# Hybrid SSD and attention layer with top-two routing over sixteen experts

A Trainium2 kernel in Tile, and a series of changes to it. Each change is traced through the code, then its result is given.

The kernel projects 512 tokens, runs a state-space branch and an attention branch, merges them through w_o, and then routes each token to two of sixteen experts. Large products split every F32 operand into a high and a low F32R part and accumulate three matmuls per tile in PSUM. Most of SBUF is cut once into the FM and RM chunk pools, PSUM into eight bank tiles, and a chunk or bank is reused as soon as its earlier user has been traced; the dependency tracking then supplies the waits. For the experts, ranks from selb become one-hot matrices, matmuls with aux turn those into token indices and gate weights in bix, and an indirect DMA gathers the rows from h2d. moed first receives ALPHA times x1, and each expert adds its weighted result to it by an accumulating scatter, while `in_order` pins the traced order on the named engines.

## The inputs

The reference program's inputs, by name, type and shape:

~~~text
x: float32 [1, 512, 1024]
c: float32 [1, 1024]
w_mod: float32 [1, 1024, 6144]
b_mod: float32 [1, 6144]
w_in: float32 [1, 1024, 6680]
conv_w: float32 [1, 4, 2048]
conv_b: float32 [1, 2048]
dt_bias: float32 [1, 16]
a_log: float32 [1, 16]
d_skip: float32 [1, 16]
ssd_norm_w: float32 [1, 1024]
forget_b: float32 [1, 8]
w_ssd_o: float32 [1, 1024, 1024]
w_att_o: float32 [1, 512, 1024]
w_o: float32 [1, 1024, 1024]
ln1_g: float32 [1, 1024]
ln1_b: float32 [1, 1024]
w_router_group: float32 [1, 1024, 4]
b_router_group: float32 [1, 4]
w_router_expert: float32 [1, 1024, 16]
b_router_expert: float32 [1, 16]
w_gate: float32 [1, 16, 1024, 512]
w_up: float32 [1, 16, 1024, 512]
w_down: float32 [1, 16, 512, 1024]
ln2_g: float32 [1, 1024]
ln2_b: float32 [1, 1024]
~~~

## The kernel

This version passes the check below. Parts that the changes do not touch are left out, as marked.

~~~python
from contextlib import ExitStack, contextmanager
import concourse.bass as bass
import concourse.tile as tile
from concourse import mybir
from concourse.bass import ds
from concourse.masks import make_identity
from concourse._compat import with_exitstack
F32 = mybir.dt.float32
F32R = mybir.dt.float32r
BF16 = mybir.dt.bfloat16
I32 = mybir.dt.int32
AF = mybir.ActivationFunctionType
ALU = mybir.AluOpType
AX = mybir.AxisListType
P = 128
S = 512
D = 1024
NT = S // P
KT = D // P
FF = 512
NE = 16
ALPHA = 2.0 ** 0.25
EPS = 1e-5
NEG = -1.0e30
BIG = 32768.0
UNIT = 512
EVAC = 400
LA, SA = 1, 2
W3 = 4
XS = 3
S0, S1, S2 = 2, 4, 6
AHEAD = [6] * 13
class Chunk:
    def __init__(self, mem, tl, u0, n):
        self.mem, self.tl, self.u0, self.n = mem, tl, u0, n
        self.ap = mem.tiles[tl][:, u0 * UNIT:(u0 + n) * UNIT]
    def v(self, *dims):
        n = 1
        for d in dims:
            n *= d
        a = self.ap[:, :n]
        if len(dims) == 1:
            return a
        if len(dims) == 2:
            return a.rearrange("p (a b) -> p a b", b=dims[1])
        return a.rearrange("p (a b c) -> p a b c", b=dims[1], c=dims[2])
    def free(self):
        self.mem.free(self)
class Mem:
    def __init__(self, pool, name, n_units, dtype, per_tile=4):
        self.tiles, self.state, self.clock, self.name, self.kept, self.packed = [], [], 0, name, 0, False
        while n_units > 0:
            n = min(per_tile, n_units)
            self.tiles.append(pool.tile([P, n * UNIT], dtype, name=f"{name}{len(self.tiles)}"))
            self.state.append([0] * n)
            n_units -= n
    def room(self, n, reserve=0):
        if sum(x is not None for st in self.state for x in st) < n + reserve:
            return False
        return any(None not in st[u:u + n] for st in self.state for u in range(0, len(st) - n + 1, n))
    def alloc(self, n):
        best = None
        for t, st in enumerate(self.state):
            for u in range(0, len(st) - n + 1, n):
                run = st[u:u + n]
                if None in run:
                    continue
                key = (n < 4 and t < self.kept, self.packed and None not in st, max(run), t, u)
                if best is None or key < best:
                    best = key
        if best is None:
            raise RuntimeError(f"{self.name}: no room for {n} units: {self.state}")
        t, u = best[-2:]
        for i in range(u, u + n):
            self.state[t][i] = None
        return Chunk(self, t, u, n)
    def free(self, ch):
        self.clock += 1
        for i in range(ch.u0, ch.u0 + ch.n):
            assert self.state[ch.tl][i] is None
            self.state[ch.tl][i] = self.clock
class Banks:
    def __init__(self, tiles):
        self.tiles, self.i = tiles, 0
    def get(self):
        self.i += 1
        return self.tiles[(self.i - 1) % len(self.tiles)]
@with_exitstack
def hybrid_layer(ctx: ExitStack, tc: tile.TileContext, A, out, dump=None):
    nc = tc.nc
    def dbg(name, ap):
        if dump is not None and name in dump:
            nc.sync.dma_start(dump[name], ap)
    cp = ctx.enter_context(tc.tile_pool(name="cp", bufs=1))
    psp = ctx.enter_context(tc.tile_pool(name="psp", bufs=1, space=bass.MemoryType.PSUM))
    banks = [psp.tile([P, 512], F32, name=f"bank{i}") for i in range(8)]
    mm = Banks(banks[0:3])
    tr = Banks(banks[3:5])
    sc = Banks(banks[5:8])
    FM = Mem(cp, "fm", 46, F32)
    RM = Mem(cp, "rm", 48, F32R)
# ... lines 102 to 106 left out
    def row_bcast(src, n, off=0):
        return bass.AP(tensor=src.tensor, offset=src.offset + off, ap=[[0, P], [1, n]])
    xts = []
    for i in range(NT):
        c_ = FM.alloc(2)
        nc.sync.dma_start(c_.v(D), x2[i * P:(i + 1) * P, :])
        xts.append(c_)
    rwc = FM.alloc(1)
    rw = rwc.ap[0:112, 0:P]
# ... lines 116 to 120 left out
    ident = cp.tile([P, P], F32, name="ident")
    make_identity(nc, ident)
    itf = cp.tile([P, P], F32, name="itf")
    nc.gpsimd.iota(itf, pattern=[[1, P]], base=0, channel_multiplier=0, allow_small_or_imprecise_dtypes=True)
    pcol = cp.tile([P, 1], F32, name="pcol")
    nc.gpsimd.iota(pcol, pattern=[[1, 1]], base=0, channel_multiplier=1, allow_small_or_imprecise_dtypes=True)
    tri = cp.tile([P, P], F32, name="tri")
    nc.vector.tensor_scalar(tri, itf, pcol, None, op0=ALU.is_ge)
    negm = cp.tile([P, P], F32, name="negm")
    nc.vector.tensor_scalar(negm, itf, pcol, NEG, op0=ALU.is_gt, op1=ALU.mult)
    ones = cp.tile([P, P], F32, name="ones")
    nc.vector.memset(ones, 1.0)
    epsc = cp.tile([P, 1], F32, name="epsc")
    nc.vector.memset(epsc, EPS)
    bias24 = cp.tile([P, 24], F32, name="bias24")
    nc.sync.dma_start(bias24[:, 0:16], row_bcast(A["dt_bias"], 16))
    nc.sync.dma_start(bias24[:, 16:24], row_bcast(A["forget_b"], 8))
    nega = cp.tile([P, 16], F32, name="nega")
    nc.sync.dma_start(nega, row_bcast(A["a_log"], 16))
    dsk = cp.tile([P, 8], F32, name="dsk")
# ... lines 141 to 148 left out
    nc.sync.dma_start(wdf[:, :, 16:24], w_in_k[:, :, 4624:4632])
    colp = tr.get()
    nc.tensor.transpose(colp[:, 0:112], rw, ident[0:112, 0:112])
    cols = cp.tile([P, 112], F32, name="cols")
# ... lines 153 to 155 left out
    ctan = cp.tile([P, KT], F32, name="ctan")
    nc.scalar.activation(ctan, cols[:, 0:8], AF.Tanh, scale=0.5)
    cact = cp.tile([P, KT], F32, name="cact")
    nc.vector.scalar_tensor_tensor(cact, ctan, 1.0, cols[:, 0:8], op0=ALU.add, op1=ALU.mult)
    nc.vector.tensor_scalar(cact, cact, 0.5, None, op0=ALU.mult)
    def ln_stats(src, name):
        st = cp.tile([P, 2, 6], F32, name=f"st_{name}")
        mv = cp.tile([P, 4], F32, name=f"mv_{name}")
        for hf in range(2):
            nc.vector.bn_stats(st[:, hf, :], src[:, hf * 512:(hf + 1) * 512])
        nc.vector.bn_aggr(mv[:, 0:2], st)
        nc.scalar.activation(mv[:, 2:3], mv[:, 1:2], AF.Sqrt, bias=epsc)
        nc.vector.reciprocal(mv[:, 2:3], mv[:, 2:3])
        return mv
# ... lines 170 to 174 left out
    def split(hi, lo, src):
        nc.scalar.copy(hi, src)
        nc.vector.tensor_tensor(lo, src, hi.bitcast(F32), op=ALU.subtract)
    class Stream:
        def __init__(self):
            self.raws, self.parts, self.raw_of = [], [], {}
            self.nload = self.nsplit = self.ntake = 0
            self.load_ahead, self.split_ahead = 3, 2
        def add(self, units, loads, parts):
            for n, part in enumerate(parts):
                self.parts.append((len(self.raws), n == len(parts) - 1) + part)
            self.raws.append((units, loads))
        def load(self, upto, must):
            while self.nload < len(self.raws) and self.nload <= upto:
                units, loads = self.raws[self.nload]
                if self.nload > must and not FM.room(units):
                    return
                raw = FM.alloc(units)
                loads(raw)
                self.raw_of[self.nload] = raw
                self.nload += 1
        def pump(self):
            pos = self.ntake
            while True:
                if self.nsplit < len(self.parts):
                    at = self.parts[self.nsplit][0]
                    self.load(at + self.load_ahead, at if self.nsplit <= pos else -1)
                if self.nsplit >= len(self.parts) or self.nsplit > pos + self.split_ahead:
                    return
                r, last, units, view, shape = self.parts[self.nsplit]
                if r >= self.nload or (self.nsplit > pos and not RM.room(2 * units)):
                    return
                hi = RM.alloc(units)
                if self.nsplit > pos and not RM.room(units):
                    hi.free()
                    return
                lo = RM.alloc(units)
                hv, lv = hi.v(*shape), lo.v(*shape)
                split(hv, lv, view(self.raw_of[r]))
                if last:
                    self.raw_of.pop(r).free()
                self.parts[self.nsplit] = (r, hi, lo, hv, lv)
                self.nsplit += 1
        def take(self):
            self.pump()
            self.ntake += 1
            r = self.parts[self.ntake - 1][1:]
            self.parts[self.ntake - 1] = (self.parts[self.ntake - 1][0],)
            return r
# ... lines 224 to 227 left out
        def loads(raw):
            r = raw.v(k_tiles, n * P)
            j = 0
            while j < n:
                m = 1
                while j + m < n and offs[j + m] == offs[j] + m * P:
                    m += 1
                nc.sync.dma_start(r[:, :, j * P:(j + m) * P], wk[:, :, offs[j]:offs[j] + m * P])
                j += m
        def view(j):
            return lambda raw: raw.v(k_tiles, n * P)[:, :, j * P:(j + 1) * P]
        u = k_tiles * P // UNIT
        ws.add(u * n, loads, [(u, view(j), (k_tiles, P)) for j in range(n)])
    def rows_of(w, k0, nk):
        return w.rearrange("(k p) n -> p k n", p=P)[:, k0:k0 + nk, :]
    def add_rows(w, k0, nk, n):
        def loads(raw):
            nc.sync.dma_start(raw.v(nk, n), rows_of(w, k0, nk))
        def view(t):
            return lambda raw: raw.v(2, D)[:, t, :]
        ws.add(4, loads, [(2, view(t), (D,)) for t in range(2)])
# ... lines 249 to 265 left out
    class Experts:
        def __init__(self, experts, raws, parts):
            self.src = []
            for wg_, wu_, wd_ in experts:
                for w in (wg_, wu_):
                    self.src += [(rows_of(w, k0, 4), 4, FF) for k0 in (0, 4)]
                self.src += [(rows_of(wd_, k0, 2), 2, D) for k0 in (0, 2)]
            self.raws, self.parts = raws, parts
            self.state = (0, 0, 0, 0)
        @property
        def state(self):
            return self.nload, self.nsplit, self.ntake, self.ndrop
        @state.setter
        def state(self, st):
            self.nload, self.nsplit, self.ntake, self.ndrop = st
        def load(self):
            while self.nload < len(self.src) and self.nload - self.nsplit // 2 < len(self.raws):
                src, nk, n = self.src[self.nload]
                nc.sync.dma_start(self.raws[self.nload % len(self.raws)].v(nk, n), src)
                self.nload += 1
        def pump(self, ahead):
            self.load()
            while self.nsplit < min(self.ntake + ahead, 2 * len(self.src), self.ndrop + len(self.parts),
                                    2 * self.nload):
                n = self.nsplit
                hi, lo = self.parts[n % len(self.parts)]
                split(hi, lo, self.raws[n // 2 % len(self.raws)].v(2, D)[:, n % 2, :])
                self.nsplit += 1
                self.load()
        def take(self, ahead):
            self.pump(1 + ahead)
            self.ntake += 1
            assert self.nsplit >= self.ntake, (self.state, len(self.raws), len(self.parts))
            return self.parts[(self.ntake - 1) % len(self.parts)]
        def drop(self):
            self.ndrop += 1
    ew = Experts([(wg_all[e], wu_all[e], wd_all[e]) for e in range(NE)], [], [])
    w_mod_k = w_mod.rearrange("(k p) n -> p k n", p=P)
    modc = cp.tile([P, 16], F32, name="modc")
# ... lines 305 to 318 left out
    def mm3(pt, whi, wlo, act, nk, ks=None):
        for k in ks if ks is not None else range(nk):
            ah, al = act[k]
            nc.tensor.matmul(pt, whi[:, k, :], ah.ap, start=(k == 0), stop=False)
            nc.tensor.matmul(pt, whi[:, k, :], al.ap, start=False, stop=False)
            nc.tensor.matmul(pt, wlo[:, k, :], ah.ap, start=False, stop=(k == nk - 1))
# ... lines 325 to 359 left out
    def proj(act, nk):
        hi, lo, hv, lv = ws.take()
        pt = mm.get()
        mm3(pt, hv, lv, act, nk)
        hi.free()
        lo.free()
        return pt
    hp = ExitStack()
    hp.enter_context(tc.high_priority(100000))
    wdr = cp.tile([P, KT, 48], F32R, name="wdr")
# ... lines 370 to 372 left out
    i2 = cp.tile([48, 24], F32, name="i2")
# ... lines 374 to 386 left out
    for nm in ("pre", "npre", "u", "s", "s2", "pl", "sp", "a24", "tot", "dtoe"):
        sm[nm] = cp.tile([P, NT, 24], F32, name=f"sm_{nm}")
# ... lines 389 to 413 left out
    r64 = cp.tile([P, NT, 64], F32, name="r64")
    nc.vector.memset(r64, 0.0)
    nc.vector.tensor_copy(r64[:, :, 0:24], cs)
    fo = cp.tile([P, 8], F32, name="fo")
# ... lines 418 to 437 left out
    self32 = cp.tile([64, 32], F32, name="self32")
    nc.vector.tensor_tensor(self32, ident[0:64, 0:32], ident[0:64, 32:64], op=ALU.add)
    selT = cp.tile([64, 24], F32R, name="selT")
# ... lines 441 to 468 left out
    def proj_in():
        return ready.pop(0) if ready else proj(hT, KT)
    for g in range(4):
# ... lines 472 to 534 left out
        for t in range(2):
            j = 2 * g + t
            Ms = []
            for hh in range(2):
# ... lines 539 to 541 left out
                M = FM.alloc(1)
# ... lines 543 to 550 left out
            E = FM.alloc(1)
# ... lines 552 to 601 left out
    for j in range(4):
# ... lines 603 to 613 left out
        mxs = cp.tile([P, 2, NT, 2], F32, name=f"mxs{j}")
        for hh in range(2):
# ... lines 616 to 622 left out
            for i in range(NT):
# ... lines 624 to 628 left out
                L = FM.alloc(1)
# ... lines 630 to 645 left out
                PT = FM.alloc(1)
# ... lines 647 to 663 left out
    wr = cp.tile([P, KT, 20], F32, name="wr")
    nc.sync.dma_start(wr[:, :, 0:4], A["w_router_group"][0].rearrange("(k p) n -> p k n", p=P))
    nc.sync.dma_start(wr[:, :, 4:20], A["w_router_expert"][0].rearrange("(k p) n -> p k n", p=P))
    br = cp.tile([P, 20], F32, name="br")
# ... lines 668 to 670 left out
    def mod_row(idx, plus, row, col=None):
        def piece(j):
# ... lines 673 to 675 left out
            bt = cp.tile([1, 256], F32, name=f"bt{idx}_{j}", tag="bt", bufs=2)
# ... lines 677 to 690 left out
    col2 = cp.tile([P, 2, KT], F32, name="col2")
# ... lines 692 to 695 left out
    def some():
        if todo:
            todo.pop(0)()
    ys = []
    for j in range(8):
        pt = proj(gT, KT)
        y = FM.alloc(1)
        nc.scalar.mul(y.ap, pt, 0.5)
        ys.append(y)
        some()
    for hi, lo in gT:
# ... lines 707 to 709 left out
    for j in range(4):
        hi, lo = RM.alloc(1), RM.alloc(1)
        nc.scalar.copy(hi.ap, oF[j].ap)
        nc.vector.tensor_tensor(lo.ap, oF[j].ap, hi.ap.bitcast(F32), op=ALU.subtract)
        oF[j].free()
        oT.append((hi, lo))
    ya = []
    for j in range(8):
        pt = proj(oT, 4)
        y = FM.alloc(1)
        nc.scalar.mul(y.ap, pt, 0.5)
        ya.append(y)
        some()
    for hi, lo in oT:
        hi.free()
        lo.free()
    mg = []
    for j in range(8):
        for y in (ys[j], ya[j]):
# ... lines 729 to 733 left out
        nc.vector.tensor_tensor(ys[j].ap, ys[j].ap, ya[j].ap, op=ALU.add)
        hi, lo = RM.alloc(1), RM.alloc(1)
        nc.scalar.copy(hi.ap, ys[j].ap)
        nc.vector.tensor_tensor(lo.ap, ys[j].ap, hi.ap.bitcast(F32), op=ALU.subtract)
        dbg(f"m{j}", ys[j].ap)
        ys[j].free()
        ya[j].free()
        mg.append((hi, lo))
    for hi, lo in hT:
        hi.free()
        lo.free()
    rtc = [FM.alloc(4), 0]
    def rtile(nm, shape, dt=F32):
        if dt is not F32:
            return cp.tile(shape, dt, name=f"rt_{nm}")
        n = 1
        for d in shape[1:]:
            n *= d
        a = rtc[0].ap[:, rtc[1]:rtc[1] + n]
        rtc[1] += -(-n // 2) * 2
        assert rtc[1] <= 4 * UNIT
        for ax_ in range(len(shape) - 1, 1, -1):
            a = a.rearrange("p (a b) -> p a b", b=shape[ax_]) if ax_ == len(shape) - 1 else \
                a.rearrange("p (a b) c -> p a b c", b=shape[ax_])
        return a
# ... lines 759 to 772 left out
    nc.vector.memset(bigb[:, 0:1], BIG / P)
    while todo:
        some()
    ln1c = FM.alloc(4)
    ln1g, ln1b = (ln1c.v(2, D)[:, t, :] for t in range(2))
    nc.sync.dma_start(ln1g, row_bcast(A["ln1_g"], D))
    nc.sync.dma_start(ln1b, row_bcast(A["ln1_b"], D))
    wo = [ws.take() for _ in range(KT)]
    xrc = [FM.alloc(4) for _ in range(2)]
    xrs = [c_.v(2, D)[:, t, :] for c_ in xrc for t in range(2)]
    for i in range(NT):
        nc.sync.dma_start(xrs[i], x2[i * P:(i + 1) * P, :])
    for _ in range(W3):
        ew.raws.append(FM.alloc(4))
    ew.load()
    lg = rtile("lg", [P, NT, 20])
    gm, m1c, m2c, tmx = (rtile(n, [P, NT]) for n in ("gm", "m1c", "m2c", "tmx"))
    tg, pen = rtile("tg", [P, NT, 4]), rtile("pen", [P, NT, 4])
    t16, em, oh1, oh2, rk = (rtile(n, [P, NT, 16]) for n in ("t16", "em", "oh1", "oh2", "rk"))
    selb = rtile("selb", [P, NT, 16], BF16)
    mm2 = Banks([banks[0], banks[1], banks[2], banks[5]])
    blg, brk = banks[6], banks[7]
    def first_max(mx, src, t, tm, dst=None):
        nc.vector.tensor_reduce(mx, src, axis=AX.X, op=ALU.max)
        nc.vector.scalar_tensor_tensor(t, src, mx, rev[:, 0:t.shape[-1]], op0=ALU.is_equal, op1=ALU.mult)
        nc.vector.tensor_reduce(tm, t, axis=AX.X, op=ALU.max)
        if dst is not None:
            nc.vector.tensor_scalar(dst, t, tm, None, op0=ALU.is_equal)
    def route(i):
        nc.vector.tensor_tensor(lg[:, i, :], blg[:, i * 20:(i + 1) * 20], br, op=ALU.add)
        tm = tmx[:, i:i + 1]
        first_max(gm[:, i:i + 1], lg[:, i, 0:4], tg[:, i, :], tm)
        nc.vector.tensor_scalar(pen[:, i, :], tg[:, i, :], tm, NEG, op0=ALU.not_equal, op1=ALU.mult)
        nc.vector.tensor_tensor(em[:, i, :].rearrange("p (g e) -> p g e", e=4),
                                lg[:, i, 4:20].rearrange("p (g e) -> p g e", e=4),
                                pen[:, i, :].unsqueeze(2).to_broadcast([P, 4, 4]), op=ALU.add)
        first_max(m1c[:, i:i + 1], em[:, i, :], t16[:, i, :], tm, oh1[:, i, :])
        nc.vector.scalar_tensor_tensor(em[:, i, :], oh1[:, i, :], 2.0 * NEG, em[:, i, :], op0=ALU.mult, op1=ALU.add)
        first_max(m2c[:, i:i + 1], em[:, i, :], t16[:, i, :], tm)
        nc.vector.scalar_tensor_tensor(selb[:, i, :], t16[:, i, :], tm, oh1[:, i, :], op0=ALU.is_equal, op1=ALU.add)
    def ranks(i):
        pr = brk[:, i * 16:(i + 1) * 16]
        for c in range(i):
            nc.tensor.matmul(pr, onesb, selb[:, c, :], start=(c == 0), stop=False)
        nc.tensor.matmul(pr, trisb, selb[:, i, :], start=(i == 0), stop=True)
        return nc.vector.scalar_tensor_tensor(rk[:, i, :], pr, 1.0, selb[:, i, :], op0=ALU.add, op1=ALU.mult)
    @contextmanager
    def in_order(engines):
        traced = nc.cur_bb.bb.instructions
        n, prev = len(traced), {}
        yield
        for ins in traced[n:]:
            if ins.engine in engines:
                if ins.engine in prev:
                    tc.add_manual_dep(ins, prev[ins.engine], mybir.DependencyInfo(
                        mybir.DependencyClass.NoSync, mybir.DependencyReason.DATA), reason="in_order")
                prev[ins.engine] = ins.name
    h2s, h2Ts, wps = [None] * NT, [None] * NT, [None] * NT
    def w_o(i):
        wps[i] = [mm2.get(), mm2.get()]
        tsl = slice(i * P, (i + 1) * P)
        for halves in ((0,), (1,)) if i == NT - 1 else ((0, 1),):
            for k in range(KT):
                mh, ml = mg[k]
                wh, wl = wo[k][0:2]
                for sta, mov in ((mh, wh), (mh, wl), (ml, wh)):
                    for hf in halves:
                        nc.tensor.matmul(wps[i][hf], sta.ap[:, tsl], mov.ap[:, hf * 512:(hf + 1) * 512],
                                         start=(k == 0 and sta is mh and mov is wh),
                                         stop=(k == KT - 1 and sta is ml))
    def norms(i):
        r, mv = xrs[i], cp.tile([P, 8], F32, name=f"mv_{i}")
        h2s[i], h2Ts[i] = FM.alloc(2), FM.alloc(2)
        h2, junk = h2s[i].v(D), h2Ts[i].v(D)
        for hf in range(2):
            hs = slice(hf * 512, (hf + 1) * 512)
            nc.vector.tensor_tensor(h2[:, hs], wps[i][hf], gt1[:, hs], op=ALU.mult)
        nc.vector.scalar_tensor_tensor(r, r, ALPHA, h2, op0=ALU.mult, op1=ALU.add, accum_out=mv[:, 0:1])
        for n, (dst, gain, bias, acc) in enumerate(((r, ln1g, ln1b, mv[:, 4:5]), (h2, sc2, sh2, None))):
            m_, v_ = mv[:, 4 * n + 1:4 * n + 2], mv[:, 4 * n + 2:4 * n + 3]
            nc.vector.tensor_scalar(m_, mv[:, 4 * n:4 * n + 1], -1.0 / D, None, op0=ALU.mult)
            nc.scalar.activation(junk, r, AF.Square, bias=m_, accum_out=v_)
            nc.scalar.activation(v_, v_, AF.Sqrt, bias=epsc, scale=1.0 / D)
            if dst is r:
                nc.vector.scalar_tensor_tensor(h2, r, m_, gain, op0=ALU.add, op1=ALU.mult)
            else:
                nc.vector.scalar_tensor_tensor(h2, r, m_, gain, op0=ALU.add, op1=ALU.mult)
            nc.vector.reciprocal(v_, v_)
            if acc is not None:
                nc.vector.scalar_tensor_tensor(dst, h2, v_, bias, op0=ALU.mult, op1=ALU.add, accum_out=acc)
            else:
                nc.vector.scalar_tensor_tensor(dst, h2, v_, bias, op0=ALU.mult, op1=ALU.add)
        nc.sync.dma_start(h2d[i * P:(i + 1) * P, :], h2)
    def logits(i):
        h2T, h2 = h2Ts[i].v(D), h2s[i].v(D)
        for hf in range(2):
            pt = tr.get()
            for k in range(4):
                nc.tensor.transpose(pt[:, k * P:(k + 1) * P], h2[:, (4 * hf + k) * P:(4 * hf + k + 1) * P], ident)
            nc.scalar.copy(h2T[:, hf * 512:(hf + 1) * 512], pt)
        h2s[i].free()
        for k in range(KT):
            nc.tensor.matmul(blg[:, i * 20:(i + 1) * 20], h2T[:, k * P:(k + 1) * P], wr[:, k, :],
                             start=(k == 0), stop=(k == KT - 1))
        h2Ts[i].free()
        keep_x1(i)
    def keep_x1(i):
        r = xrs[i]
        nc.scalar.mul(r, r, ALPHA)
        nc.sync.dma_start(moed[i * P:(i + 1) * P, :], r)
    def last(i, between):
        r = xrs[i]
        h2a, h2b = h2s[i] = FM.alloc(2), FM.alloc(2)
        h2Ts[i] = FM.alloc(2)
        t, h2, h2T = h2a.v(D), h2b.v(D), h2Ts[i].v(D)
        halves = [slice(hf * 512, (hf + 1) * 512) for hf in range(2)]
        st = cp.tile([P, 2, 6], F32, name="st_l")
        mv = cp.tile([P, 4], F32, name="mv_l")
        def stat():
            nc.vector.bn_aggr(mv[:, 0:2], st)
            nc.scalar.activation(mv[:, 2:3], mv[:, 1:2], AF.Sqrt, bias=epsc)
            nc.vector.reciprocal(mv[:, 2:3], mv[:, 2:3])
        for hf, hs in enumerate(halves):
            nc.vector.tensor_tensor(t[:, hs], wps[i][hf], gt1[:, hs], op=ALU.mult)
            nc.vector.scalar_tensor_tensor(r[:, hs], r[:, hs], ALPHA, t[:, hs], op0=ALU.mult, op1=ALU.add)
            nc.vector.bn_stats(st[:, hf, :], r[:, hs])
        stat()
        for hf, hs in enumerate(halves):
            nc.vector.scalar_tensor_tensor(r[:, hs], r[:, hs], mv[:, 0:1], ln1g[:, hs], op0=ALU.subtract, op1=ALU.mult)
            nc.vector.scalar_tensor_tensor(r[:, hs], r[:, hs], mv[:, 2:3], ln1b[:, hs], op0=ALU.mult, op1=ALU.add)
            nc.vector.bn_stats(st[:, hf, :], r[:, hs])
        stat()
        nc.vector.scalar_tensor_tensor(mv[:, 3:4], mv[:, 0:1], -1.0, mv[:, 2:3], op0=ALU.mult, op1=ALU.mult)
        for hf, hs in enumerate(halves):
            nc.scalar.activation(t[:, hs], r[:, hs], AF.Identity, bias=mv[:, 3:4], scale=mv[:, 2:3])
        for hf, hs in enumerate(halves):
            nc.vector.tensor_tensor(h2[:, hs], t[:, hs], sc2[:, hs], op=ALU.mult)
            nc.vector.tensor_tensor(h2[:, hs], h2[:, hs], sh2[:, hs], op=ALU.add)
        nc.sync.dma_start(h2d[i * P:(i + 1) * P, :], h2)
        for hf in range(2):
            pt = tr.get()
            for k in range(4 * hf, 4 * hf + 4):
                nc.tensor.transpose(pt[:, k % 4 * P:(k % 4 + 1) * P], t[:, k * P:(k + 1) * P], ident)
            for k in range(4 * hf, 4 * hf + 4):
                nc.scalar.activation(h2T[:, k * P:(k + 1) * P], pt[:, k % 4 * P:(k % 4 + 1) * P], AF.Identity,
                                     bias=col2[:, 1, k:k + 1], scale=col2[:, 0, k:k + 1])
        for k in range(KT):
            nc.tensor.matmul(blg[:, i * 20:(i + 1) * 20], h2T[:, k * P:(k + 1) * P], wr[:, k, :],
                             start=(k == 0), stop=(k == KT - 1))
        between()
        keep_x1(i)
        for c_ in (h2a, h2b, h2Ts[i]):
            c_.free()
    ET = mybir.EngineType
    bg, bua, bub, by0, by1 = banks[0], banks[1], banks[2], banks[5], banks[6]
    bix = banks[7]
    xTb, hTb, xgb, yob, sgs = [], [], [], [], []
    def setup_experts():
        for hi, lo in mg:
            hi.free()
            lo.free()
        for t in wo:
            t[0].free()
            t[1].free()
        for c_ in (gt1c, sc2c, sh2c):
            c_.free()
        RM.packed = FM.packed = True
        for _ in range(2):
            xTb.append((RM.alloc(2), RM.alloc(2)))
            hTb.append((RM.alloc(1), RM.alloc(1)))
        while RM.room(4):
            c_ = RM.alloc(4)
            ew.parts.append((c_.ap[:, 0:D], c_.ap[:, D:2 * D]))
        xgb.extend(FM.alloc(2) for _ in range(2))
        for c_ in xgb:
            nc.gpsimd.memset(c_.v(D), 0.0)
        yob.extend(FM.alloc(2) for _ in range(3))
        sgs.extend(FM.alloc(1) for _ in range(2))
        ew.raws.append(ln1c)
        ew.raws.append(xrc[1])
        ew.load()
    ohb = rtile("ohb", [P, 2, NT, P], BF16)
    ohx = rtile("ohx", [P, NT, P], BF16)
    rkx = rtile("rkx", [P, NT])
    ixs = [rtile(f"ix{t}", [P, 1], I32) for t in range(5)]
    gws = [rtile(f"gw{t}", [P, 1]) for t in range(5)]
    def onehots(oh, ranks):
        for c in range(NT):
            nc.vector.tensor_scalar(oh[:, c, :], itb, ranks[:, c:c + 1], None, op0=ALU.is_equal)
    def tokens(t, oh, xg, au, n0=0, n1=5):
        pi = bix[:, 64 + n0:64 + n1]
        nc.tensor.matmul(pi, onesb, bigb[:, n0:n1], start=True, stop=False)
        for c in range(NT):
            nc.tensor.matmul(pi, oh[:, c, :], au(c)[:, n0:n1], start=False, stop=(c == NT - 1))
        if n0 == 0:
            nc.vector.tensor_scalar(ixs[t], bix[:, 64:65], bix[:, 65:66], None, op0=ALU.add)
            nc.gpsimd.indirect_dma_start(out=xg.v(D), out_offset=None, in_=h2d[:, :],
                                         in_offset=bass.IndirectOffsetOnAxis(ap=ixs[t][:, 0:1], axis=0),
                                         bounds_check=S - 1, oob_is_err=False)
        if n1 == 5:
            nc.vector.tensor_reduce(gws[t], bix[:, 66:69], axis=AX.X, op=ALU.add)
    def base_tokens(e, n0=0, n1=5):
        tokens(e % 4, ohb[:, e % 2], xgb[e % 2], lambda c: aux[:, c, e, :], n0, n1)
    def x_split(xg, dst):
        hi, lo = dst
        for hf in range(2):
            pt = tr.get()
            for k in range(4):
                nc.tensor.transpose(pt[:, k * P:(k + 1) * P], xg.v(D)[:, (4 * hf + k) * P:(4 * hf + k + 1) * P], ident)
            sl = slice(hf * 512, (hf + 1) * 512)
            nc.scalar.copy(hi.v(D)[:, sl], pt)
            nc.vector.tensor_tensor(lo.v(D)[:, sl], pt, hi.v(D)[:, sl].bitcast(F32), op=ALU.subtract)
    def gates_of_all():
        ge = rtile("ge", [P, NT, 4])
        nc.vector.tensor_tensor(ge, lg[:, :, 0:4], gm.unsqueeze(2).to_broadcast([P, NT, 4]), op=ALU.subtract)
        nc.scalar.activation(ge, ge, AF.Exp)
        gp, ew, p1, p2 = (rtile(n, [P, NT]) for n in ("gp", "ew", "p1", "p2"))
        nc.vector.tensor_tensor(ew, m2c, m1c, op=ALU.subtract)
        nc.scalar.activation(ew, ew, AF.Exp)
        nc.vector.tensor_tensor(oh2, selb, oh1, op=ALU.subtract)
        nc.vector.tensor_reduce(gp, ge, axis=AX.X, op=ALU.add)
        nc.vector.scalar_tensor_tensor(p1, ew, 1.0, gp, op0=ALU.add, op1=ALU.mult)
        nc.vector.reciprocal(p1, p1)
        nc.vector.tensor_tensor(p2, p1, ew, op=ALU.mult)
        nc.vector.tensor_tensor(oh1, oh1, p1.unsqueeze(2).to_broadcast([P, NT, 16]), op=ALU.mult)
        nc.vector.tensor_tensor(oh2, oh2, p2.unsqueeze(2).to_broadcast([P, NT, 16]), op=ALU.mult)
        gates = rtile("gates", [P, NT, 16])
        nc.vector.tensor_tensor(gates, oh1, oh2, op=ALU.add)
        dbg("gates", gates)
        for t in range(3):
            nc.vector.tensor_copy(aux[:, :, :, 2 + t], gates)
            if t < 2:
                nc.vector.tensor_tensor(gates, gates, aux[:, :, :, 2 + t], op=ALU.subtract)
    MAXO = 4
    cnt = rtile("cnt", [P, 16])
    cnti = rtile("cnti", [P, 17], I32)
    ext = rtile("ext", [P, 2, 16])
    nov = rtile("nov", [P, 1])
    def counts():
        pc = bix[:, 72:88]
        for c in range(NT):
            nc.tensor.matmul(pc, onesb, selb[:, c, :], start=(c == 0), stop=(c == NT - 1))
        nc.vector.tensor_copy(cnt, pc)
        nc.vector.tensor_copy(cnti[:, 0:16], cnt)
        for b in range(2):
            nc.vector.tensor_scalar(ext[:, b, :], cnt, float((b + 2) * P) + 0.5, None, op0=ALU.is_gt)
        nc.vector.tensor_reduce(nov, ext, axis=AX.XY, op=ALU.add)
        nc.vector.tensor_copy(cnti[:, 16:17], nov)
        dbg("cnt", cnt)
    def start_experts():
        onehots(ohb[:, 0], rk[:, :, 0])
        base_tokens(0, 0, 2)
        counts()
        onehots(ohb[:, 1], rk[:, :, 1])
        ew.pump(S1)
        x_split(xgb[0], xTb[0])
        ew.pump(S2)
        base_tokens(1, 0, 2)
        gates_of_all()
        for e in range(2):
            base_tokens(e, 2, 5)
        onehots(ohb[:, 0], rk[:, :, 2])
    def between():
        route(2)
        for i in range(3):
            ranks(i)
    with in_order((ET.PE, ET.DVE, ET.Activation)):
        w_o(0)
        w_o(1)
        norms(0)
        logits(0)
        norms(1)
        w_o(2)
        route(0)
        logits(1)
        ew.raws.append(xrc[0])
        ew.load()
        norms(2)
        w_o(3)
        route(1)
        logits(2)
        last(3, between)
        setup_experts()
        ew.pump(S0)
        route(3)
        ranks(3)
        start_experts()
    class Ffn:
        def __init__(self, xT, hT_, sg, yo, ys_):
            self.xh, self.xl = xT[0].v(KT, P), xT[1].v(KT, P)
            self.hh, self.hl = hT_
            self.sg, self.yo, self.ys = sg, yo, ys_
        def pair(self, outs, k, wh, wl, first, last, sh, sl):
            for n, (sta, mov) in enumerate(((sh, wh), (sh, wl), (sl, wh))):
                for pt, cs_ in outs:
                    nc.tensor.matmul(pt, sta[:, k, :], mov[:, cs_], start=(first and n == 0), stop=(last and n == 2))
        def up(self, bank, kp, part, cs_):
            hv, lv = (p_.rearrange("p (a b) -> p a b", b=FF) for p_ in part)
            for t in range(2):
                k = 2 * kp + t
                self.pair([(bank, cs_)], k, hv[:, t, :], lv[:, t, :], k == 0, k == 7, self.xh, self.xl)
        def silu(self, bank):
            nc.scalar.activation(self.sg.ap, bank, AF.Silu)
        def hid(self, pu, pt):
            sg = self.sg
            for half in range(2):
                cs_ = slice(half * 256, half * 256 + 256)
                ins = nc.vector.tensor_tensor(sg.ap[:, cs_], sg.ap[:, cs_], pu[:, cs_], op=ALU.mult)
                for t in (2 * half, 2 * half + 1):
                    nc.tensor.transpose(pt[:, t * P:(t + 1) * P], sg.ap[:, t * P:(t + 1) * P], ident)
                nc.scalar.copy(self.hh.ap[:, cs_], pt[:, cs_])
                nc.vector.tensor_tensor(self.hl.ap[:, cs_], pt[:, cs_], self.hh.ap[:, cs_].bitcast(F32),
                                        op=ALU.subtract)
            return ins
        def down(self, kf, part):
            self.pair([(self.ys[0], slice(0, 512)), (self.ys[1], slice(512, 1024))], kf, part[0], part[1],
                      kf == 0, kf == 3, self.hh.v(4, P), self.hl.v(4, P))
        def add(self, t):
            yo = self.yo
            for hf, b in enumerate(self.ys):
                hs = slice(hf * 512, (hf + 1) * 512)
                nc.vector.scalar_tensor_tensor(yo.v(D)[:, hs], b, gws[t], gt2[:, hs], op0=ALU.mult, op1=ALU.mult)
            nc.gpsimd.indirect_dma_start(out=moed[:, :], out_offset=bass.IndirectOffsetOnAxis(ap=ixs[t][:, 0:1], axis=0),
                                         in_=yo.v(D), in_offset=None, bounds_check=S - 1, oob_is_err=False,
                                         compute_op=ALU.add)
    def expert(e, strm, more=False, before=None):
        o = 1 - e % 2
        f = Ffn(xTb[e % 2], hTb[e % 2], sgs[e % 2], yob[e % 2], (by0, by1))
        fx = Ffn(xTb[o], hTb[o], sgs[o], yob[2], (bg, bua))
        if strm is ew and e + 2 < NE:
            base_tokens(e + 2)
        if more:
            nc.vector.tensor_scalar(rkx, rk[:, :, e], float(P), None, op0=ALU.subtract)
            onehots(ohx, rkx)
            tokens(4, ohx, yob[2], lambda c: aux[:, c, e, :])
        if before is not None:
            before()
        kept = []
        def part(n, run):
            p_ = strm.take(AHEAD[n])
            run(p_)
            if more and n < 8:
                kept.append(p_)
            else:
                strm.drop()
        for kp in range(4):
            part(kp, lambda p_: f.up(bg, kp, p_, slice(0, 512)))
        f.silu(bg)
        for kp in range(4):
            part(4 + kp, lambda p_: f.up(bua, kp, p_, slice(0, 512)))
            if more and kp == XS:
                x_split(yob[2], xTb[o])
        ins = f.hid(bua, bub)
        with tc.issue_after(ins.ins):
            if more:
                for kp in range(8):
                    fx.up((by0, by1)[kp // 4], kp % 4, kept[kp], slice(0, 512))
                    strm.drop()
                    strm.pump(AHEAD[8])
                    if kp == 3:
                        fx.silu(by0)
                fx.hid(by1, bub)
            if strm is ew and e + 1 < NE:
                x_split(xgb[o], xTb[o])
                if e + 3 < NE:
                    onehots(ohb[:, o], rk[:, :, e + 3])
            def downs(kf, p_):
                f.down(kf, p_)
                if more:
                    fx.down(kf, p_)
            for kf in range(4):
                part(8 + kf, lambda p_: downs(kf, p_))
            if more:
                fx.add(4)
            strm.pump(AHEAD[12])
        return f
    n_toks = [nc.values_load(cnti[0:1, e:e + 1], min_val=0, max_val=S) for e in range(NE)]
    finish = None
    for e in range(NE):
        at = ew.state, tr.i
        with tc.If(n_toks[e] <= P) as cmp:
            f = expert(e, ew, before=finish)
        after = ew.state
        ew.state, tr.i = at
        with cmp.Else():
            expert(e, ew, True, finish)
        assert after == ew.state
        finish = lambda f=f, e=e: f.add(e % 4)
    r_ = [c_.v(2, D) for c_ in ew.raws[-3:]]
    ln2g, ln2b, ms, junk = r_[0][:, 0, :], r_[0][:, 1, :], [q_[:, t, :] for q_ in r_[1:] for t in range(2)], yob[0].v(D)
    nc.sync.dma_start(ln2g, row_bcast(A["ln2_g"], D))
    nc.sync.dma_start(ln2b, row_bcast(A["ln2_b"], D))
# ... lines 1165 to 1191 left out
    def over(t):
        if t == 0:
            over_tables()
        e_reg = nc.sync.value_load(oei[0:1, t:t + 1], min_val=0, max_val=NE - 1)
        strm = Experts([[w[ds(e_reg, 1)].rearrange("e k n -> (e k) n") for w in (wg_all, wu_all, wd_all)]],
                       ew.raws[:-3], ew.parts)
        strm.pump(AHEAD[12])
        nc.vector.tensor_tensor(rkt, rk, ohe[:, t:t + 1, :].to_broadcast([P, NT, 16]), op=ALU.mult)
        nc.vector.tensor_reduce(rkx, rkt, axis=AX.X, op=ALU.add)
        nc.vector.tensor_scalar(rkx, rkx, ob[:, t:t + 1], None, op0=ALU.subtract)
# ... lines 1202 to 1205 left out
        nc.vector.tensor_copy(auxc, auxf)
        onehots(ohx, rkx)
        tokens(t % 2, ohx, xgb[t % 2], lambda c: auxc[:, c, :])
        x_split(xgb[t % 2], xTb[t % 2])
        expert(t, strm).add(t % 2)
    with ExitStack() as nest:
        for t in range(MAXO):
            nest.enter_context(tc.If(n_over > t))
# ... lines 1214 to 1216 left out
    for i in range(NT):
        m = ms[i]
        if i % 2:
            mv = cp.tile([P, 4], F32, name=f"mv_c{i}")
# ... lines 1221 to 1233 left out
_INS = ['x', 'c', 'w_mod', 'b_mod', 'w_in', 'conv_w', 'conv_b', 'dt_bias', 'a_log', 'd_skip', 'ssd_norm_w',
        'forget_b', 'w_ssd_o', 'w_att_o', 'w_o', 'ln1_g', 'ln1_b', 'w_router_group', 'b_router_group',
        'w_router_expert', 'b_router_expert', 'w_gate', 'w_up', 'w_down', 'ln2_g', 'ln2_b']
def kernel(**inputs):
# ... lines 1238 to 1244 left out
    for name in _INS:
        a = _np.ascontiguousarray(inputs[name])
        arrays[f"in_{name}"] = a
        args[name] = nc.dram_tensor(f"in_{name}", a.shape, _mybir.dt.from_np(a.dtype), kind="ExternalInput").ap()
    out = nc.dram_tensor("out_0", (1, S, D), F32, kind="ExternalOutput").ap()
    with _tile.TileContext(nc) as tc:
        hybrid_layer(tc, args, out)
    r = _run(nc, [arrays], core_ids=[0])
    return r.results[0]["out_0"]
~~~

## The check

Each version is built for the chip and then run in the instruction-level simulator with its race detector on. The run must end, and the outputs must be finite and agree with the reference within bounds. A version can fail by a data race (a PSUM bank conflict among them), a semaphore race, a deadlock, NaN or inf, wrong values, a read of memory that it has not written, or a refusal by the build. The simulator fills memory that was never written with NaN and refuses most reads of bytes that still belong to an earlier tile. Tile gives a tile its slot at its first write; tiles of one tag take their slots in the order in which the code first writes them, while other ready work may be reordered; a deadlock over slots is found when the kernel is built.

## Change 1, to the kernel above

~~~diff
--- before.py
+++ after.py
@@ -875,7 +875,6 @@
             nc.tensor.matmul(blg[:, i * 20:(i + 1) * 20], h2T[:, k * P:(k + 1) * P], wr[:, k, :],
                              start=(k == 0), stop=(k == KT - 1))
         h2Ts[i].free()
-        keep_x1(i)
     def keep_x1(i):
         r = xrs[i]
         nc.scalar.mul(r, r, ALPHA)
~~~

The change removes the keep_x1(i) call at the end of logits, leaving the call in last. Two things are to be checked: whether xrs[0] and xrs[1] have had all needed reads before ew.load refills xrc[0], and whether every row of moed is written before the accumulating indirect_dma_start in Ffn.add reads it.

norms(i) leaves x1 in `r`, which is xrs[i], and its second pass reads it for h2. xrs[0] and xrs[1] are the two halves of xrc[0]. After logits(1), `ew.raws.append(xrc[0])` makes five raws while nload is 4, so `ew.load()` sends source 4 to raws[4 % 5], which is xrc[0]. That DMA is held behind the reads in norms(0) and norms(1), so every issued read is safe. The read that carried x1 out of xrs[0] and xrs[1] was in keep_x1; it is no longer issued, and weights replace x1.

keep_x1 scales r and stores it with `nc.sync.dma_start(moed[i * P:(i + 1) * P, :], r)`. logits called it for i = 0, 1 and 2, and last(3, between) calls it for i = 3. Only rows 384:512 now get that store.

Ffn.add scatters with `compute_op=ALU.add`, and the Trainium skill (DMA: Bandwidth & Descriptors) states that an accumulating DMA reads its destination. Rows 0:384 hold the NaN of memory never written, and NaN plus any expert's output is NaN, so three whole 128-row blocks of moed stay NaN.

Verdict: it produces NaN or inf.

Result: the version produced NaN or inf.

~~~text
NonfiniteError: moed_96 has 131072 nan elements, 100%
~~~

## Change 2, to the kernel above

~~~diff
--- before.py
+++ after.py
@@ -28,7 +28,7 @@
 LA, SA = 1, 2
 W3 = 4
 XS = 3
-S0, S1, S2 = 2, 4, 6
+S0, S1 = 5, 6
 AHEAD = [6] * 13
 class Chunk:
     def __init__(self, mem, tl, u0, n):
@@ -916,41 +916,65 @@
             for k in range(4 * hf, 4 * hf + 4):
                 nc.scalar.activation(h2T[:, k * P:(k + 1) * P], pt[:, k % 4 * P:(k % 4 + 1) * P], AF.Identity,
                                      bias=col2[:, 1, k:k + 1], scale=col2[:, 0, k:k + 1])
+        between()
         for k in range(KT):
             nc.tensor.matmul(blg[:, i * 20:(i + 1) * 20], h2T[:, k * P:(k + 1) * P], wr[:, k, :],
                              start=(k == 0), stop=(k == KT - 1))
-        between()
         keep_x1(i)
         for c_ in (h2a, h2b, h2Ts[i]):
             c_.free()
     ET = mybir.EngineType
-    bg, bua, bub, by0, by1 = banks[0], banks[1], banks[2], banks[5], banks[6]
-    bix = banks[7]
-    xTb, hTb, xgb, yob, sgs = [], [], [], [], []
-    def setup_experts():
-        for hi, lo in mg:
-            hi.free()
-            lo.free()
-        for t in wo:
-            t[0].free()
-            t[1].free()
-        for c_ in (gt1c, sc2c, sh2c):
-            c_.free()
-        RM.packed = FM.packed = True
-        for _ in range(2):
-            xTb.append((RM.alloc(2), RM.alloc(2)))
-            hTb.append((RM.alloc(1), RM.alloc(1)))
-        while RM.room(4):
-            c_ = RM.alloc(4)
-            ew.parts.append((c_.ap[:, 0:D], c_.ap[:, D:2 * D]))
-        xgb.extend(FM.alloc(2) for _ in range(2))
-        for c_ in xgb:
-            nc.gpsimd.memset(c_.v(D), 0.0)
-        yob.extend(FM.alloc(2) for _ in range(3))
-        sgs.extend(FM.alloc(1) for _ in range(2))
+    def between():
+        route(2)
+        for i in range(3):
+            ranks(i)
+    with in_order((ET.PE, ET.DVE, ET.Activation)):
+        w_o(0)
+        w_o(1)
+        norms(0)
+        logits(0)
+        norms(1)
+        w_o(2)
+        route(0)
+        logits(1)
+        ew.raws.append(xrc[0])
+        ew.load()
+        norms(2)
+        w_o(3)
+        route(1)
+        logits(2)
+        last(3, between)
         ew.raws.append(ln1c)
         ew.raws.append(xrc[1])
         ew.load()
+        route(3)
+        ranks(3)
+    for hi, lo in mg:
+        hi.free()
+        lo.free()
+    for t in wo:
+        t[0].free()
+        t[1].free()
+    for c_ in (gt1c, sc2c, sh2c):
+        c_.free()
+    dbg("lg", lg)
+    bg, bua, bub, by0, by1 = banks[0], banks[1], banks[2], banks[5], banks[6]
+    tr = Banks([banks[3], banks[4]])
+    bix = banks[7]
+    RM.packed = True
+    xTb = [(RM.alloc(2), RM.alloc(2)) for _ in range(2)]
+    hTb = [(RM.alloc(1), RM.alloc(1)) for _ in range(2)]
+    while RM.room(4):
+        c_ = RM.alloc(4)
+        ew.parts.append((c_.ap[:, 0:D], c_.ap[:, D:2 * D]))
+    FM.packed = True
+    xgb = [FM.alloc(2) for _ in range(2)]
+    for c_ in xgb:
+        nc.gpsimd.memset(c_.v(D), 0.0)
+    yob = [FM.alloc(2) for _ in range(3)]
+    sgs = [FM.alloc(1) for _ in range(2)]
+    while FM.room(4):
+        ew.raws.append(FM.alloc(4))
     ohb = rtile("ohb", [P, 2, NT, P], BF16)
     ohx = rtile("ohx", [P, NT, P], BF16)
     rkx = rtile("rkx", [P, NT])
@@ -1003,6 +1027,7 @@
             nc.vector.tensor_copy(aux[:, :, :, 2 + t], gates)
             if t < 2:
                 nc.vector.tensor_tensor(gates, gates, aux[:, :, :, 2 + t], op=ALU.subtract)
+        base_tokens(0, 2, 5)
     MAXO = 4
     cnt = rtile("cnt", [P, 16])
     cnti = rtile("cnti", [P, 17], I32)
@@ -1019,44 +1044,17 @@
         nc.vector.tensor_reduce(nov, ext, axis=AX.XY, op=ALU.add)
         nc.vector.tensor_copy(cnti[:, 16:17], nov)
         dbg("cnt", cnt)
-    def start_experts():
+    with in_order((ET.DVE, ET.Activation)):
         onehots(ohb[:, 0], rk[:, :, 0])
         base_tokens(0, 0, 2)
         counts()
         onehots(ohb[:, 1], rk[:, :, 1])
+        gates_of_all()
+        ew.pump(S0)
+        x_split(xgb[0], xTb[0])
         ew.pump(S1)
-        x_split(xgb[0], xTb[0])
-        ew.pump(S2)
-        base_tokens(1, 0, 2)
-        gates_of_all()
-        for e in range(2):
-            base_tokens(e, 2, 5)
+        base_tokens(1)
         onehots(ohb[:, 0], rk[:, :, 2])
-    def between():
-        route(2)
-        for i in range(3):
-            ranks(i)
-    with in_order((ET.PE, ET.DVE, ET.Activation)):
-        w_o(0)
-        w_o(1)
-        norms(0)
-        logits(0)
-        norms(1)
-        w_o(2)
-        route(0)
-        logits(1)
-        ew.raws.append(xrc[0])
-        ew.load()
-        norms(2)
-        w_o(3)
-        route(1)
-        logits(2)
-        last(3, between)
-        setup_experts()
-        ew.pump(S0)
-        route(3)
-        ranks(3)
-        start_experts()
     class Ffn:
         def __init__(self, xT, hT_, sg, yo, ys_):
             self.xh, self.xl = xT[0].v(KT, P), xT[1].v(KT, P)
~~~

The change dissolves setup_experts and start_experts into inline code, moves between() ahead of the router matmuls in last, reorders the expert start-up, and leaves PE out of its in_order. Two things are to be checked: whether the accumulation groups in bix each finish before another start clears that bank, and whether base_tokens(0, 2, 5) reads finished aux gates and expert 0's one-hots in ohb[:, 0].

brk and bix are both banks[7]: ranks uses columns 0:64, tokens uses 64:69 and counts uses 72:88. The Trainium skill (PSUM — Partial Sum Buffer) states that a first matmul clears the written-bits of its whole bank and leaves the data. The dependency tracking keeps any two accesses to one bank of one tile in traced order, with or without PE in `in_order`, though two TensorE instructions get queue order only. The groups are traced whole: ranks(3), base_tokens(0, 0, 2), counts, base_tokens(0, 2, 5), base_tokens(1). Each reaches its stop matmul before the next start, so no partial sum is overwritten. The moved between() puts ranks(0) to ranks(2) there too, ahead of them; its route(2) reads blg columns 40:60, which logits(2) finished.

In gates_of_all the loop `for t in range(3)` fills aux[:, :, :, 2:5], and `base_tokens(0, 2, 5)` follows the loop, so its matmuls wait for all three copies. ohb[:, 0] was written by `onehots(ohb[:, 0], rk[:, :, 0])`, and the next onehots targets ohb[:, 1]. The rewrite with rk[:, :, 2] is traced last and waits for those reads, so gws[0] gets expert 0's gates. The chunks appended to ew.raws are safe too: nsplit is 0 until `ew.pump(S0)`, so nload never passes len(raws) before then, and source n stays in raws[n] until its split.

Verdict: it passes the check.

Result: the version passed the check.

## Change 3, to the kernel above

~~~diff
--- before.py
+++ after.py
@@ -1027,10 +1027,9 @@
         ew.pump(S1)
         x_split(xgb[0], xTb[0])
         ew.pump(S2)
-        base_tokens(1, 0, 2)
+        base_tokens(1)
         gates_of_all()
-        for e in range(2):
-            base_tokens(e, 2, 5)
+        base_tokens(0, 2, 5)
         onehots(ohb[:, 0], rk[:, :, 2])
     def between():
         route(2)
~~~

The change makes one full base_tokens(1) call before gates_of_all in place of two partial calls around it, and keeps base_tokens(0, 2, 5) after. Two things are to be checked: whether ohb[:, 0] still holds expert 0's one-hots when base_tokens(0, 2, 5) reads it, and whether aux[:, :, 1, 2:5] holds the gates when base_tokens(1) reads it for gws[1].

`onehots(ohb[:, 0], rk[:, :, 0])` opens start_experts, and the next onehots call writes ohb[:, 1]. base_tokens(1) selects ohb[:, 1 % 2], so it leaves ohb[:, 0] alone. `base_tokens(0, 2, 5)` reads ohb[:, 0] before `onehots(ohb[:, 0], rk[:, :, 2])`, which is traced after it and waits for that read. The first place holds.

With its defaults, base_tokens(1) passes n0 = 0 and n1 = 5, so for every c tokens issues a matmul whose moving operand is aux[:, c, 1, 0:5]. Columns 2, 3 and 4 are the gate columns, written in gates_of_all by `nc.vector.tensor_copy(aux[:, :, :, 2 + t], gates)`. The gates_of_all() call stands on the line after base_tokens(1). The copies cannot move ahead: `in_order` holds DVE to traced order, and base_tokens(1) ends with a DVE tensor_reduce into gws[1] that needs those matmuls.

So at c = 0 the PE reads five columns of aux of which three have not been written. The later call names expert 0 alone, so gws[1] would still hold the product of those unwritten columns when expert 1's add uses it, on a chip as well.

Verdict: it reads memory that it has not written, or goes out of bounds.

Result: the version read memory that it had not written, or went out of bounds.

~~~text
RuntimeError: Attempt to read data for sbuf tensor rt_aux_3518 (id: 94) accessed memory that's partially uninitialized
~~~
